# A change to a kernel

A Trainium2 kernel in Tile for eight cores. Each change is traced through the code before it is run; then its result is given, and at the end why.

## The inputs

From the reference program:

~~~python
D_MODEL = 2048
BATCH = 1
SEQ = 256
DEPTH = 1
CHUNK = 64
Q_BLOCK = 128
CONV_WIDTH = D_MODEL // 2
ATTN_WIDTH = D_MODEL - CONV_WIDTH
CONV_KERNEL = 31
N_HEADS = 8
V_HEAD_DIM = ATTN_WIDTH // N_HEADS
QK_HEAD_DIM = V_HEAD_DIM // 2
D_FF = 5632
N_MOD = 9
IN_WIDTH = 2 * CONV_WIDTH + 3 * ATTN_WIDTH
EPS = 1e-6
NEG_INF = -1e30
kernel_name = 'hybrid_conformer_diffattn_macaron_block'
_drawn_inputs = setup_float32
def setup_float32(seed: int = 0) -> dict:
    key = jax.random.key(0)
    ks = jax.random.split(key, 26)
    f32 = jnp.float32
    D, L = D_MODEL, DEPTH
    def nrm(k, shape, std):
        return jax.random.normal(k, shape, f32) * std
    return {
        'x': nrm(ks[0], (BATCH, SEQ, D), 1.0),
        'c': nrm(ks[1], (BATCH, D), 1.0),
        'w_ada': nrm(ks[2], (L, D, N_MOD * D), 0.5 * D ** -0.5),
        'b_ada': nrm(ks[3], (L, N_MOD * D), 0.01),
        'g_pre': 1.0 + nrm(ks[4], (L, 3, D), 0.02),
        'g_post': 1.0 + nrm(ks[5], (L, 3, D), 0.02),
        'w_ffn1_gate': nrm(ks[6], (L, D, D_FF), D ** -0.5),
        'w_ffn1_up': nrm(ks[7], (L, D, D_FF), D ** -0.5),
        'w_ffn1_down': nrm(ks[8], (L, D_FF, D), D_FF ** -0.5),
        'w_in': nrm(ks[9], (L, D, IN_WIDTH), D ** -0.5),
        'b_in_conv': nrm(ks[10], (L, 2 * CONV_WIDTH), 0.02),
        'w_dw': nrm(ks[11], (L, CONV_KERNEL, CONV_WIDTH), CONV_KERNEL ** -0.5),
        'b_dw': nrm(ks[12], (L, CONV_WIDTH), 0.02),
        'conv_ln_g': 1.0 + nrm(ks[13], (L, CONV_WIDTH), 0.02),
        'conv_ln_b': nrm(ks[14], (L, CONV_WIDTH), 0.02),
        'lam_q1': nrm(ks[15], (L, QK_HEAD_DIM), 0.1),
        'lam_k1': nrm(ks[16], (L, QK_HEAD_DIM), 0.1),
        'lam_q2': nrm(ks[17], (L, QK_HEAD_DIM), 0.1),
        'lam_k2': nrm(ks[18], (L, QK_HEAD_DIM), 0.1),
        'subln_g': 1.0 + nrm(ks[19], (L, V_HEAD_DIM), 0.02),
        'w_out': nrm(ks[20], (L, CONV_WIDTH + ATTN_WIDTH, D), (CONV_WIDTH + ATTN_WIDTH) ** -0.5),
        'w_ffn2_gate': nrm(ks[21], (L, D, D_FF), D ** -0.5),
        'w_ffn2_up': nrm(ks[22], (L, D, D_FF), D ** -0.5),
        'w_ffn2_down': nrm(ks[23], (L, D_FF, D), D_FF ** -0.5),
    }
def setup_float32(seed=0):
    import zlib
    import numpy as np
    out = dict(_drawn_inputs(seed))
    spreads = {}
    factors = {'b_ada': 3.969,
     'g_pre': 6.218,
     'g_post': 7.78,
     'b_in_conv': 22.445,
     'b_dw': 8.0,
     'conv_ln_g': 36.788,
     'conv_ln_b': 37.711,
     'lam_q1': 4.996,
     'lam_k1': 6.773,
     'lam_q2': 5.318,
     'lam_k2': 8.0,
     'subln_g': 34.344}
    for name, (base, spread) in spreads.items():
        noise = np.random.default_rng([zlib.crc32(name.encode()), seed]).standard_normal(out[name].shape)
        drawn = base * np.exp(spread * noise) if base else spread * noise
        out[name] = __import__('jax').numpy.asarray(drawn.astype(out[name].dtype))
    for name, factor in factors.items():
        out[name] = (out[name] * factor).astype(out[name].dtype)
    return out
def setup_inputs():
    return {k: jnp.asarray(v).astype(jnp.bfloat16) for k, v in setup_float32(0).items()}
~~~

## The kernel

This version passes the check below.

~~~python
import numpy as np
import concourse.bass as bass
import concourse.tile as tile
from concourse import mybir
from concourse.masks import make_identity
BF = mybir.dt.bfloat16
F16 = mybir.dt.float16
F32 = mybir.dt.float32
I32 = mybir.dt.int32
AF = mybir.ActivationFunctionType
ALU = mybir.AluOpType
AX = mybir.AxisListType
GROUPS = [list(range(8))]
ALL8 = ("core_a", "core_b", "hbm")
D = 2048
KT = 16
SEQ = 256
FF = 704
EPS = 1e-6
NEG = -1e30
NH = 2
TG = SEQ // NH
TO = TG // 8
LAM_INIT = 0.8 - 0.6
LEAD = 6
def input_shard_spec():
    return {
        "c": (None, ALL8),
        "w_ada": (None, ALL8, None),
        "w_ffn1_gate": (None, None, ALL8),
        "w_ffn1_up": (None, None, ALL8),
        "w_ffn1_down": (None, ALL8, None),
        "w_ffn2_gate": (None, None, ALL8),
        "w_ffn2_up": (None, None, ALL8),
        "w_ffn2_down": (None, ALL8, None),
        "w_dw": (None, None, ALL8),
        "b_dw": (None, ALL8),
        "conv_ln_g": (None, ALL8),
        "conv_ln_b": (None, ALL8),
    }
def kernel(tc: tile.TileContext, ins: dict, outs: list) -> None:
    import contextlib
    nc = tc.nc
    pid = nc.partition_id()
    ET = mybir.EngineType
    with contextlib.ExitStack() as es:
        es.enter_context(nc.allow_low_precision("bf16 operands"))
        es.enter_context(nc.allow_non_contiguous_dma(reason="small vectors"))
        es.enter_context(tc.manual_schedule(engines={ET.PE, ET.Activation, ET.DVE, ET.Pool, ET.SP}))
        _body(tc, nc, es, pid, ins, outs[0])
def _body(tc, nc, es, pid, ins, out):
    cp = es.enter_context(tc.sbuf_pool(name="const", bufs=1))
    wgu = es.enter_context(tc.sbuf_pool(name="wgu", bufs=16))
    wdp = es.enter_context(tc.sbuf_pool(name="wdp", bufs=5))
    wap = es.enter_context(tc.sbuf_pool(name="wap", bufs=3))
    wk = es.enter_context(tc.sbuf_pool(name="work", bufs=1))
    wk2 = es.enter_context(tc.sbuf_pool(name="work2", bufs=2))
    pmm = es.enter_context(tc.psum_pool(name="pmm", bufs=6))
    pst = es.enter_context(tc.psum_pool(name="pst", bufs=2))
    def mmps():
        return pmm.tile([128, 512], F32, name="mm")
    def stps():
        return pst.tile([128, 512], F32, name="st")
    def trps(dt=BF):
        return pst.tile([128, 1024], dt, name="tr", tag="st")
    INFLIGHT = [3200]
    loads = []
    def sync_dep(a, b, why):
        tc.add_manual_dep(a.ins, b.ins.name,
                          mybir.DependencyInfo(mybir.DependencyClass.Sync, mybir.DependencyReason.DATA), reason=why)
    def load(dst, src, n, after=None):
        i = nc.sync.dma_start(out=dst, in_=src)
        t = n * 3.03
        for p, d in reversed(loads):
            t += d
            if t > INFLIGHT[0]:
                sync_dep(i, p, "bounded DMA queue")
                break
        if after is not None:
            sync_dep(i, after, "exchange first")
        loads.append((i, n * 3.03))
    ada_w = {}
    def load_ada(i):
        t = wap.tile([128, 2, D], BF, name="ada")
        for j in range(2):
            for q in range(2):
                load(t[:, j, q * 1024:(q + 1) * 1024],
                     ins["w_ada"][0, j * 128:(j + 1) * 128, i * D + q * 1024:i * D + (q + 1) * 1024], 262)
        ada_w[i] = t
    def load_gu(l):
        res = []
        for kt in range(KT):
            t = wgu.tile([128, 2, FF], BF, name="gu")
            for a, n in enumerate(("gate", "up")):
                load(t[:, a, :], ins[f"w_ffn{l}_{n}"][0, kt * 128:(kt + 1) * 128, :], 180, pend0[2] if l == 1 and kt == 0 else None)
            res.append(t)
            if l == 1 and kt == 0:
                load_x(1)
        return res
    wd_tail = cp.tile([128, D], BF, name="wd_tail")
    def load_d(l):
        res = [wdp.tile([128, D], BF, name="wd") for _ in range(5)] + [wd_tail]
        for q in range(2):
            for i in range(6):
                n = 128 if i < 5 else 64
                load(res[i][0:n, q * 1024:(q + 1) * 1024], ins[f"w_ffn{l}_down"][0, i * 128:i * 128 + n, q * 1024:(q + 1) * 1024], 2 * n)
        return res
    stc = cp.tile([2, 128], BF, name="stc")
    nc.sync.dma_start(out=stc[:], in_=ins["c"][0].rearrange("(j p) -> j p", p=128))
    load_ada(1)
    load_ada(0)
    xs = []
    xt = cp.tile([128, 2, D], BF, name="xt", tag="xt")
    def load_x(i, after=None):
        t = xt[:, i, :]
        for q in range(2):
            load(t[:, q * 1024:(q + 1) * 1024], ins["x"][0, i * 128:(i + 1) * 128, q * 1024:(q + 1) * 1024], 262, after)
        xs.append(t)
    load_x(0)
    nc.scalar.preload_act_table_set("natural_log_exp_and_others")
    stA = cp.tile([96, 128], BF, name="stA")
    nc.scalar.dma_start(out=stA[0:48, :], in_=ins["g_pre"][0].rearrange("l (k p) -> (l k) p", p=128))
    nc.scalar.dma_start(out=stA[48:96, :], in_=ins["g_post"][0].rearrange("l (k p) -> (l k) p", p=128))
    stB = cp.tile([128, 128], BF, name="stB")
    nc.scalar.dma_start(out=stB[:], in_=ins["b_ada"][0, 0:16384].rearrange("(k p) -> k p", p=128))
    stC = cp.tile([16, 128], BF, name="stC")
    nc.scalar.dma_start(out=stC[:], in_=ins["b_ada"][0, 16384:18432].rearrange("(k p) -> k p", p=128))
    ident = cp.tile([128, 128], BF, name="ident")
    make_identity(nc, ident[:])
    ones_d = cp.tile([128, 128], BF, name="ones_d")
    nc.vector.memset(ones_d[:], 1.0 / D)
    ones_v = cp.tile([128, 128], BF, name="ones_v")
    nc.vector.memset(ones_v[:], 1.0 / 128.0)
    ones_f = cp.tile([128, 128], F32, name="ones_f")
    nc.vector.memset(ones_f[:], 1.0)
    ones_c = cp.tile([128, 1], F32, name="ones_c")
    nc.vector.memset(ones_c[:], 1.0 / 1024.0)
    nc.vector.memset(wd_tail[64:128, :], 0.0)
    sg = cp.tile([128, 6, TG], F32, name="sg")
    nc.vector.memset(sg[64:128, 5, :], 0.0)
    at = []
    for g in range(NH):
        t = cp.tile([128, 6, TG], BF, name=f"at{g}")
        nc.vector.memset(t[64:128, 5, :], 0.0)
        at.append(t)
    epsv = cp.tile([128, 1], F32, name="epsv")
    nc.vector.memset(epsv[:], EPS)
    def rstd_of(ms, n, name, scale=1.0):
        y = wk2.tile([128, n], F32, name=f"ny_{name}")
        nc.scalar.activation(y[:], ms, AF.Ln, bias=epsv[:, 0:1], scale=scale)
        nc.scalar.activation(y[:], y[:], AF.Exp, scale=-0.5)
        return y
    def sigmoid_in(dst, src, bias=0.0):
        nc.vector.tensor_scalar(dst, src, bias, -44.0, ALU.add, ALU.max)
    def sigmoid_out(dst):
        nc.scalar.activation(dst, dst, AF.Exp, scale=-1.0)
        nc.scalar.activation(dst, dst, AF.Ln, bias=1.0)
        nc.scalar.activation(dst, dst, AF.Exp, scale=-1.0)
    def sigmoid(dst, src, bias=0.0):
        sigmoid_in(dst, src, bias)
        sigmoid_out(dst)
    ps = trps()
    nc.tensor.transpose(ps[:, 0:2], stc[:, :], ident[0:2, 0:2])
    cT = cp.tile([128, 2, 2], BF, name="cT")
    cth = cp.tile([128, 2], F32, name="cth")
    sigmoid(cth[:], ps[:, 0:2])
    nc.vector.tensor_mul(cth[:], cth[:], ps[:, 0:2])
    nc.vector.tensor_copy(cT[:, :, 0], cth[:])
    nc.vector.tensor_sub(cT[:, :, 1], cth[:], cT[:, :, 0])
    NV = 37
    stD = cp.tile([NV, 128], BF, name="stD")
    table = np.zeros((8, 128, TO + 1), np.float32)
    for r in range(8):
        table[r, r * TO:(r + 1) * TO, 0:TO] = np.eye(TO)
        table[r, :, TO] = -(2.0 ** -(r + 1.0))
    table_d = nc.inline_tensor(table.reshape(8 * 128, TO + 1), name="per_core")
    tablet = cp.tile([128, TO + 1], F32, name="tablet")
    nc.scalar.dma_start(out=tablet[:], in_=table_d[bass.ds(pid * 128, 128), :])
    nslope = tablet[:, TO:TO + 1]
    nc.scalar.dma_start(out=stD[0:31, :], in_=ins["w_dw"][0])
    nc.scalar.dma_start(out=stD[31:32, :], in_=ins["b_dw"][:, :])
    nc.scalar.dma_start(out=stD[32:33, :], in_=ins["conv_ln_g"][:, :])
    nc.scalar.dma_start(out=stD[33:34, :], in_=ins["conv_ln_b"][:, :])
    nc.scalar.dma_start(out=stD[34:35, :], in_=ins["subln_g"][:, :])
    nc.scalar.dma_start(out=stD[35:37, :], in_=ins["b_in_conv"][0].rearrange("(a c) -> a c", a=2)[:, bass.ds(pid * 128, 128)])
    gpp = cp.tile([128, 96], F32, name="gpp")
    bada = cp.tile([128, 144], F32, name="bada")
    ps = trps()
    nc.tensor.transpose(ps[:, 0:96], stA[:, :], ident[0:96, 0:96])
    nc.vector.tensor_copy(gpp[:], ps[:, 0:96])
    ps = trps()
    nc.tensor.transpose(ps[:, 0:128], stB[:, :], ident[:, :])
    nc.tensor.transpose(ps[:, 128:144], stC[:, :], ident[0:16, 0:16])
    nc.vector.tensor_copy(bada[:], ps[:, 0:144])
    mod, ada_rec = {}, {}
    class Stage:
        def __init__(self, name, outs, n):
            self.cm = tc.collective(replica_groups=GROUPS, shared_outs=outs, sems=n, stream=name)
            self.cc = self.cm.__enter__()
            self.free = list(self.cc.sems)
        def send(self, dst, src, **kw):
            sem = self.free.pop(0)
            inc = self.cc.remote_dma_broadcast_einops(dst, src, remote_sem=sem, **kw)
            self.cc.wait_inc(sem, inc, acquire=[dst])
            return self.cc.last_trigger
        def close(self):
            assert not self.free
            self.cm.__exit__(None, None, None)
    def ada_buf(ids):
        return cp.tile([128, 8, len(ids) * 16], F32, name=f"adar{ids[0]}")
    def rr_bufs():
        return [wk.tile([128, 2, 8, 8 * TO], BF, name=f"rr{g}") for g in range(NH)]
    def ada_send(st, ids, rec):
        n = len(ids)
        part = cp.tile([128, n * 16], F32, name=f"adap{ids[0]}")
        ps = stps()
        for a, i in enumerate(ids):
            w = ada_w[i]
            for m in range(16):
                for j in range(2):
                    nc.tensor.matmul(ps[:, (a * 16 + m) * 2:(a * 16 + m) * 2 + 2], lhsT=w[:, j, m * 128:(m + 1) * 128],
                                     rhs=cT[:, j, :], start=j == 0, stop=j == 1)
        red = nc.vector.tensor_reduce(part[:], ps[:, 0:n * 32].rearrange("p (f u) -> p f u", u=2), AX.X, ALU.add)
        st.send(rec[:], part[:], repeat="R p f -> S p R f")
        return ids, rec, red
    def ada_recv(pending):
        ids, rec, _ = pending
        n = len(ids)
        res = cp.tile([128, n * 16], F32, name=f"adas{ids[0]}")
        nc.vector.tensor_reduce(res[:], rec[:].rearrange("p r f -> p f r"), AX.X, ALU.add)
        for a, i in enumerate(ids):
            m = cp.tile([128, 16], F32, name=f"mod{i}")
            nc.vector.tensor_add(m[:], res[:, a * 16:(a + 1) * 16], bada[:, i * 16:(i + 1) * 16])
            mod[i] = m
    def scale_vec(i, l):
        t = cp.tile([128, 16], F32, name=f"A{l}")
        nc.vector.scalar_tensor_tensor(t[:], mod[i][:], 1.0, gpp[:, l * 16:(l + 1) * 16], ALU.add, ALU.mult)
        return t
    def gate_vec(i, l, f):
        t = cp.tile([128, 16], F32, name=f"G{l}")
        nc.vector.scalar_tensor_tensor(t[:], mod[i][:], f, gpp[:, 48 + l * 16:48 + (l + 1) * 16], ALU.mult, ALU.mult)
        return t
    h1 = cp.tile([128, KT, SEQ], F16, name="h1", tag="h1")
    def x_stats(i):
        junk = wk.tile([128, D], BF, name="junk", tag=f"rr{i}")
        ss = wk2.tile([128, 1], F32, name="ss")
        nc.scalar.activation(junk[:], xs[i], AF.Square, accum_out=ss[:])
        return rstd_of(ss[:], 1, "x", scale=1.0 / D)
    def x_diag(r):
        dg = wk2.tile([128, 128], F16, name="dg")
        nc.vector.tensor_scalar(dg[:], ident[:], r[:, 0:1], None, ALU.mult)
        return dg
    def x_mod(i, dg, q):
        ps = mmps() if i or q < 3 else stps()
        for k in range(4):
            kt = q * 4 + k
            nc.tensor.matmul(ps[:, k * 128:(k + 1) * 128], lhsT=xs[i][:, kt * 128:(kt + 1) * 128], rhs=dg[:], start=True, stop=True)
        yield
        for k in range(4):
            kt = q * 4 + k
            dst = h1[:, kt, i * 128:(i + 1) * 128]
            if (q % 2 if i else q == 3):
                nc.scalar.activation(dst, ps[:, k * 128:(k + 1) * 128], AF.Identity, bias=S1[:, kt:kt + 1], scale=A1[:, kt:kt + 1])
            else:
                nc.vector.tensor_scalar(dst, ps[:, k * 128:(k + 1) * 128], A1[:, kt:kt + 1], S1[:, kt:kt + 1], ALU.mult, ALU.add)
        yield
    rec = ada_buf([1, 0])
    st = Stage("s0", [rec[:]], 1)
    pend0 = ada_send(st, [1, 0], rec)
    st.close()
    dg0 = x_diag(x_stats(0))
    xm = [x_mod(0, dg0, q) for q in range(4)]
    for q in range(4):
        next(xm[q])
    wg1 = load_gu(1)
    r1 = x_stats(1)
    ada_recv(pend0)
    A1 = scale_vec(1, 0)
    S1 = mod[0]
    for q in range(4):
        next(xm[q])
    dg1 = x_diag(r1)
    load_ada(2)
    wd1 = load_d(1)
    load_ada(4)
    load_ada(3)
    def gu_tiles():
        return [mmps() for _ in range(3)]
    def gu_step(wg, pts, h, g, kt):
        for i in range(5):
            for a in range(2):
                c = (i % 2) * 256 + a * 128
                nc.tensor.matmul(pts[i // 2][:, c:c + 128], lhsT=wg[kt][:, a, i * 128:(i + 1) * 128], rhs=h(kt, g),
                                 start=kt == 0 and c == 0, stop=kt == KT - 1, skip_group_check=True)
    def gu_tail(wg, pts, h, g):
        for kt in range(KT):
            for a in range(2):
                nc.tensor.matmul(pts[2][64 * a:64 * a + 64, 256:384], lhsT=wg[kt][:, a, 640:704], rhs=h(kt, g),
                                 start=False, stop=kt == KT - 1, skip_group_check=True)
    def swiglu(pts, g):
        v = [p[:].rearrange("p (i a t) -> p i a t", i=2, a=2) for p in pts]
        parts = [(128, 0, 2, v[0][:, :, 0, :], v[0][:, :, 1, :]), (128, 2, 2, v[1][:, :, 0, :], v[1][:, :, 1, :]),
                 (128, 4, 1, v[2][:, 0:1, 0, :], v[2][:, 0:1, 1, :]),
                 (64, 5, 1, pts[2][0:64, 256:384].unsqueeze(1), pts[2][64:128, 256:384].unsqueeze(1))]
        for h in range(2):
            for q, i, n, gate, up in parts[2 * h:2 * h + 2]:
                nc.vector.tensor_scalar(sg[0:q, i:i + n, :], gate, -44.0, None, ALU.max)
            t = sg[:, 0:4, :] if h == 0 else sg[:, 4:6, :]
            nc.scalar.activation(t, t, AF.Exp, scale=-1.0)
            nc.scalar.activation(t, t, AF.Ln, bias=1.0)
            nc.scalar.activation(t, t, AF.Exp, scale=-1.0)
        yield
        for h in range(2):
            for q, i, n, gate, up in parts[2 * h:2 * h + 2]:
                nc.vector.tensor_mul(sg[0:q, i:i + n, :], sg[0:q, i:i + n, :], gate)
                nc.vector.tensor_mul(at[g][0:q, i:i + n, :], sg[0:q, i:i + n, :], up)
            yield
    def down(wd, g):
        def contract(ps, m):
            for i in range(6):
                nc.tensor.matmul(ps, lhsT=wd[i][:, m * 128:(m + 1) * 128], rhs=at[g][:, i, :], start=i == 0, stop=i == 5)
        return contract
    def scatter(st, rec, contract, g):
        for c in range(2):
            snd = wk2.tile([128, 8, 8, TO], BF, name=f"snd{g}")
            for b in range(2):
                ps = mmps()
                for mm in range(4):
                    contract(ps[:, mm * 128:(mm + 1) * 128], c * 8 + b * 4 + mm)
                    if mm == 1:
                        yield
                src = ps[:].rearrange("p (m s t) -> p s m t", m=4, s=8)
                if b:
                    nc.scalar.copy(snd[:, :, 4 * b:4 * b + 4], src)
                else:
                    nc.vector.tensor_copy(snd[:, :, 4 * b:4 * b + 4], src)
                    yield
            st.send(rec[:, c], snd[:].rearrange("p s m t -> p s (m t)"), rearrange="R p S f -> S p R f")
            yield
    def bt(v):
        return v[:].unsqueeze(2).to_broadcast([128, KT, TO])
    def bk(v):
        return v[:].unsqueeze(1).to_broadcast([128, KT, TO])
    def mean_sq(src_sq):
        ps = stps()
        for kt in range(KT):
            nc.tensor.matmul(ps[:, 0:TO], lhsT=ones_d[:], rhs=src_sq[:, kt, :], start=kt == 0, stop=kt == KT - 1)
        return rstd_of(ps[:, 0:TO], TO, "t")
    xres = []
    xfs = {}
    def residual(rec, g, G, last=False):
        yps = stps()
        for c in range(2):
            for r in range(8):
                nc.tensor.matmul(yps[:, c * 8 * TO:(c + 1) * 8 * TO], lhsT=ident[:], rhs=rec[:, c, r, :], start=r == 0, stop=r == 7)
        y3 = yps[:, 0:KT * TO].rearrange("p (k t) -> p k t", t=TO)
        sq = wk2.tile([128, KT, TO], BF, name="sq")
        nc.scalar.activation(sq[:], y3, AF.Square)
        t1 = wk2.tile([128, KT, TO], F32, name="t1")
        nc.vector.tensor_mul(t1[:], y3, bt(G))
        yield
        r = mean_sq(sq)
        nc.vector.tensor_mul(t1[:], t1[:], bk(r))
        if last:
            xfs[g] = wk2.tile([128, KT, TO], BF, name="xf")
            nc.vector.tensor_add(xfs[g][:], xres[g][:], t1[:])
        else:
            nc.vector.tensor_add(xres[g][:], xres[g][:], t1[:])
        yield
    def mod_later(i):
        return lambda: mod[i]
    def next_h(st, hr, hout, g, A, S):
        xr = xres[g]
        sq = wk2.tile([128, KT, TO], BF, name="sq")
        nc.scalar.activation(sq[:], xr[:], AF.Square)
        t1 = wk2.tile([128, KT, TO], F32, name="t1")
        nc.vector.tensor_mul(t1[:], xr[:], bt(A))
        yield
        r = mean_sq(sq)
        nc.vector.tensor_mul(t1[:], t1[:], bk(r))
        hs = wk2.tile([128, KT, TO], F16, name="hs")
        nc.vector.tensor_add(hs[:], t1[:], bt(S() if callable(S) else S))
        for c in range(2):
            st.send(hr[:, c], hs[:, c * 8:(c + 1) * 8, :].rearrange("p k t -> p (k t)"), repeat="R p f -> S p R f")
        v = hr[:].rearrange("p c r (k t) -> p c k r t", t=TO)
        hout[g] = lambda kt: v[:, kt // 8, kt % 8]
        yield
    def chain(*gens):
        for x in gens:
            yield from x
    def step(gen, n=1):
        for _ in range(n):
            next(gen, None)
    def drain(gen):
        for _ in gen:
            pass
    def middle_prep():
        sel = cp.tile([128, TO], BF, name="sel")
        nc.vector.tensor_copy(sel[:], tablet[:, 0:TO])
        for g in range(NH):
            xr = cp.tile([128, KT, TO], F32, name=f"xr{g}")
            ps = stps()
            for kt in range(KT):
                nc.tensor.matmul(ps[:, kt * TO:(kt + 1) * TO], lhsT=xs[g][:, kt * 128:(kt + 1) * 128], rhs=sel[:], start=True, stop=True)
            nc.vector.tensor_copy(xr[:], ps[:, 0:KT * TO].rearrange("p (k t) -> p k t", t=TO))
            xres.append(xr)
        biasm = cp.tile([128, 2, 256], F32, name="biasm")
        nc.gpsimd.iota(biasm[:], pattern=[[128, 2], [-1, 256]], base=0, channel_multiplier=1,
                       allow_small_or_imprecise_dtypes=True)
        nc.scalar.activation(biasm[:], biasm[:], AF.Abs)
        nc.vector.tensor_scalar(biasm[:], biasm[:], nslope, None, ALU.mult)
        nc.vector.memset(biasm[0:64, 0, 64:256], NEG)
        nc.vector.memset(biasm[0:64, 1, 192:256], NEG)
        ps = trps()
        nc.tensor.transpose(ps[:, 0:NV], stD[:, :], ident[0:NV, 0:NV])
        svec = cp.tile([128, NV], F32, name="svec")
        nc.vector.tensor_copy(svec[:], ps[:, 0:NV])
        v_wdw, v_bdw, v_lng, v_lnb = svec[:, 0:31], svec[:, 31:32], svec[:, 32:33], svec[:, 33:34]
        v_bina, v_bing = svec[:, 35:36], svec[:, 36:37]
        v_sub = cp.tile([128, 1], F32, name="v_sub")
        nc.vector.tensor_scalar(v_sub[:], svec[:, 34:35], 1.0 - LAM_INIT, None, ALU.mult)
        lp = cp.tile([1, 2, 64], F32, name="lp")
        nc.vector.tensor_mul(lp[:], lamt[:, 0:4:2, :], lamt[:, 1:4:2, :])
        ls = cp.tile([1, 2], F32, name="ls")
        nc.vector.tensor_reduce(ls[:], lp[:], AX.X, ALU.add)
        nc.scalar.activation(ls[:], ls[:], AF.Exp)
        lam1 = cp.tile([1, 1], F32, name="lam1")
        nc.vector.tensor_sub(lam1[:], ls[:, 0:1], ls[:, 1:2])
        nc.vector.tensor_scalar(lam1[:], lam1[:], LAM_INIT, None, ALU.add)
        diag = cp.tile([128, 31, 128], BF, name="diag", tag="xt")
        for k in range(31):
            if k % 2:
                nc.scalar.mul(diag[:, k, :], ident[:], v_wdw[:, k:k + 1])
            else:
                nc.vector.tensor_scalar(diag[:, k, :], ident[:], v_wdw[:, k:k + 1], None, ALU.mult)
        return v_bdw, v_lng, v_lnb, v_bina, v_bing, v_sub, lam1, biasm, diag
    hh = lambda kt, g: h1[:, kt, g * TG:(g + 1) * TG]
    ptA = gu_tiles()
    for kt in range(LEAD):
        gu_step(wg1, ptA, hh, 0, kt)
        if kt >= LEAD - 2:
            for q in range(2):
                drain(x_mod(1, dg1, 2 * (kt - LEAD + 2) + q))
    lamt = cp.tile([1, 4, 64], BF, name="lamt")
    for i, n in enumerate(("lam_q1", "lam_k1", "lam_q2", "lam_k2")):
        nc.scalar.dma_start(out=lamt[:, i, :], in_=ins[n][:, :])
    ptB = None
    for kt in range(LEAD, KT):
        gu_step(wg1, ptA, hh, 0, kt)
        if kt == KT - 3:
            v_bdw, v_lng, v_lnb, v_bina, v_bing, v_sub, lam1, biasm, diag = middle_prep()
        if kt >= LEAD:
            if ptB is None:
                ptB = gu_tiles()
            gu_step(wg1, ptB, hh, 1, kt - LEAD)
    gu_tail(wg1, ptA, hh, 0)
    ps = stps()
    nc.tensor.matmul(ps[:, 0:1], lhsT=ones_f[0:1, :], rhs=lam1[:], start=True, stop=True)
    neglam = cp.tile([128, 1], F32, name="neglam")
    nc.vector.tensor_scalar(neglam[:], ps[:, 0:1], -1.0, None, ALU.mult)
    drain(swiglu(ptA, 0))
    w_in = cp.tile([128, KT, 640], BF, name="w_in", tag="w_in")
    def load_win(b):
        for q in range(4):
            load(w_in[:, q * 4:(q + 1) * 4, b * 128:(b + 1) * 128],
                 ins["w_in"][0, q * 512:(q + 1) * 512, bass.ds(pid * 128 + b * 1024, 128)].rearrange("(k p) c -> p k c", p=128), 240)
    lsr = [wk.tile([8, 256], F32, name=f"lsr{g}") for g in range(NH)]
    rec2, rec4, rec5 = ada_buf([2]), ada_buf([4, 3]), ada_buf([5])
    rr = rr_bufs()
    hr = [wk.tile([128, 2, 8, 8 * TO], F16, name=f"hr{g}") for g in range(NH)]
    st = Stage("s1", [t[:] for t in (rec2, rec4, rec5, *rr, *hr, lsr[0])], 12)
    for kt in range(KT - LEAD, KT):
        gu_step(wg1, ptB, hh, 1, kt)
        if kt == KT - 3:
            pend = ada_send(st, [2], rec2)
            load_ada(5)
            for b in (1, 0, 2):
                load_win(b)
    gu_tail(wg1, ptB, hh, 1)
    swB = swiglu(ptB, 1)
    step(swB)
    dA = scatter(st, rr[0], down(wd1, 0), 0)
    step(dA, 2)
    step(swB)
    step(dA, 2)
    drain(swB)
    drain(dA)
    ada_recv(pend)
    G1 = gate_vec(2, 0, 0.5)
    pend = ada_send(st, [4, 3], rec4)
    load_win(3)
    load_win(4)
    load_ada(7)
    w_o = cp.tile([128, 2, D], BF, name="w_o")
    for q in range(2):
        for b in range(2):
            load(w_o[:, b, q * 1024:(q + 1) * 1024], ins["w_out"][0, bass.ds(pid * 128 + b * 1024, 128), q * 1024:(q + 1) * 1024], 262)
    load_ada(6)
    INFLIGHT[0] = 1700
    wg2 = load_gu(2)
    dB = scatter(st, rr[1], down(wd1, 1), 1)
    step(dB, 3)
    RA = residual(rr[0], 0, G1)
    step(RA)
    ada_recv(pend)
    A2, S2 = scale_vec(4, 1), mod[3]
    h2 = {}
    RA = chain(RA, next_h(st, hr[0], h2, 0, A2, S2))
    step(dB)
    step(RA, 2)
    step(dB, 3)
    drain(RA)
    drain(dB)
    pend5 = ada_send(st, [5], rec5)
    RB = chain(residual(rr[1], 1, G1), next_h(st, hr[1], h2, 1, A2, S2))
    vpad = cp.tile([128, 30 + SEQ], BF, name="vpad")
    nc.vector.memset(vpad[:, 0:30], 0.0)
    qT = cp.tile([128, SEQ], F16, name="qT")
    kT = cp.tile([128, SEQ], F16, name="kT")
    vT = cp.tile([128, SEQ], BF, name="vT")
    v_tok = cp.tile([128, 2, 128], BF, name="v_tok")
    def proj(ps, b, g):
        for kt in range(KT):
            nc.tensor.matmul(ps, lhsT=w_in[:, kt, b * 128:(b + 1) * 128], rhs=h2[g](kt), start=kt == 0, stop=kt == KT - 1)
    def conv_path(lnr, g):
        ps = mmps()
        proj(ps[:, 0:128], 1, g)
        th = wk.tile([128, 2, TG], F32, name="th")
        sigmoid(th[:, 0, :], ps[:, 0:128], bias=v_bing)
        yield
        ps = mmps()
        proj(ps[:, 0:128], 0, g)
        nc.vector.scalar_tensor_tensor(vpad[:, 30 + g * TG:30 + (g + 1) * TG], ps[:, 0:128], v_bina, th[:, 0, :], ALU.add, ALU.mult)
        yield
        pc = mmps()
        for k in range(31):
            nc.tensor.matmul(pc[:, 0:TG], lhsT=diag[:, k, :], rhs=vpad[:, k + g * TG:k + (g + 1) * TG], start=k == 0, stop=k == 30)
        cv = wk.tile([128, 2, TG], F32, name=f"cv{g}")
        nc.scalar.activation(cv[:, 1, :], pc[:, 0:TG], AF.Square, bias=v_bdw)
        nc.vector.tensor_scalar(cv[:, 0, :], pc[:, 0:TG], v_bdw, None, ALU.add)
        yield
        ps = stps()
        nc.tensor.matmul(ps[0:1, 0:256], lhsT=ones_c[:, 0:1], rhs=cv[:].rearrange("p a t -> p (a t)"), start=True, stop=True)
        lst = wk.tile([1, 256], F32, name=f"lst{g}")
        nc.scalar.copy(lst[:], ps[0:1, 0:256])
        lns[g].send(lsr[g][:], lst[:], repeat="R p f -> S (R p) f")
        yield
        ps = stps()
        nc.tensor.matmul(ps[:, 0:256], lhsT=ones_f[0:8, :], rhs=lsr[g][:], start=True, stop=True)
        msq = wk.tile([128, TG], F32, name="msq")
        nc.scalar.activation(msq[:], ps[:, 0:TG], AF.Square)
        cn = wk.tile([128, TG], F32, name="cn")
        nc.vector.tensor_sub(cn[:], cv[:, 0, :], ps[:, 0:TG])
        nc.vector.tensor_sub(msq[:], ps[:, TG:256], msq[:])
        nc.vector.tensor_scalar(msq[:], msq[:], 0.0, None, ALU.max)
        yield
        r = rstd_of(msq[:], TG, "o")
        nc.vector.scalar_tensor_tensor(cn[:], cn[:], v_lng, r[:], ALU.mult, ALU.mult)
        th = wk.tile([128, 2, TG], F32, name="th")
        sigmoid_in(th[:, 0, :], cn[:], bias=v_lnb)
        yield
        sigmoid_out(th[:, 0, :])
        ycv = wk.tile([128, TG], BF, name=f"ycv{g}")
        nc.vector.scalar_tensor_tensor(ycv[:], cn[:], v_lnb, th[:, 0, :], ALU.add, ALU.mult)
        lnr[g] = ycv
        yield
    def attn_path(res, g):
        tok = slice(g * TG, (g + 1) * TG)
        nk = TG * (g + 1)
        ps = mmps()
        proj(ps[:, 0:128], 2, g)
        nc.scalar.copy(qT[:, tok], ps[:, 0:128])
        yield
        ps = mmps()
        proj(ps[:, 0:128], 3, g)
        nc.vector.tensor_copy(kT[:, tok], ps[:, 0:128])
        yield
        ps = mmps()
        proj(ps[:, 0:128], 4, g)
        nc.scalar.copy(vT[:, tok], ps[:, 0:128])
        yield
        s = wk2.tile([128, 2, 256], F32, name="s")
        for m in range(2):
            sp = mmps()
            nc.tensor.matmul(sp[:, 0:nk], lhsT=qT[64 * m:64 * m + 64, tok], rhs=kT[64 * m:64 * m + 64, 0:nk], start=True, stop=True)
            nc.vector.scalar_tensor_tensor(s[:, m, 0:nk], sp[:, 0:nk], 0.125, biasm[:, g, 0:nk], ALU.mult, ALU.add)
        pt = trps()
        nc.tensor.transpose(pt[:, 0:128], vT[:, tok], ident[:])
        nc.scalar.copy(v_tok[:, g, :], pt[:, 0:128])
        nmx = wk2.tile([128, 2], F32, name="nmx")
        nc.vector.tensor_reduce(nmx[:], s[:, :, 0:nk], AX.X, ALU.max, negate=True)
        yield
        sm = wk2.tile([128, 2], F32, name="sm")
        for m in range(2):
            nc.scalar.activation(s[:, m, 0:nk], s[:, m, 0:nk], AF.Exp, bias=nmx[:, m:m + 1], accum_out=sm[:, m:m + 1])
        yield
        rs = wk2.tile([128, 2], F32, name="rs")
        nc.vector.reciprocal(rs[:], sm[:])
        nc.vector.tensor_mul(rs[:, 1:2], rs[:, 1:2], neglam[:])
        nc.vector.tensor_scalar(s[:, 1, 0:nk], s[:, 1, 0:nk], rs[:, 1:2], None, ALU.mult)
        ab = wk.tile([128, 256], BF, name="ab")
        nc.vector.scalar_tensor_tensor(ab[:, 0:nk], s[:, 0, 0:nk], rs[:, 0:1], s[:, 1, 0:nk], ALU.mult, ALU.add)
        yield
        pt = trps()
        for kb in range(g + 1):
            nc.tensor.transpose(pt[:, kb * 128:(kb + 1) * 128], ab[:, kb * 128:(kb + 1) * 128], ident[:])
        aT = wk.tile([128, 256], BF, name="aT")
        nc.scalar.copy(aT[:, 0:nk], pt[:, 0:nk])
        yield
        po = mmps()
        for kb in range(g + 1):
            nc.tensor.matmul(po[:, 0:128], lhsT=v_tok[:, kb, :], rhs=aT[:, kb * 128:(kb + 1) * 128], start=kb == 0, stop=kb == g)
        sqo = wk2.tile([128, TG], BF, name="sqo")
        nc.scalar.activation(sqo[:], po[:, 0:128], AF.Square)
        yield
        ps = stps()
        nc.tensor.matmul(ps[:, 0:TG], lhsT=ones_v[:], rhs=sqo[:], start=True, stop=True)
        r = rstd_of(ps[:, 0:TG], TG, "o")
        yat = wk.tile([128, TG], BF, name=f"yat{g}")
        nc.vector.scalar_tensor_tensor(yat[:], po[:, 0:128], v_sub[:, 0:1], r[:], ALU.mult, ALU.mult)
        res[g] = yat
        yield
    ycs, yas = {}, {}
    st2 = []
    lns = [st]
    def mix(g):
        def con_o(ps, m):
            nc.tensor.matmul(ps, lhsT=w_o[:, 1, m * 128:(m + 1) * 128], rhs=yas[g][:], start=True, stop=False)
            nc.tensor.matmul(ps, lhsT=w_o[:, 0, m * 128:(m + 1) * 128], rhs=ycs[g][:], start=False, stop=True)
        return scatter(st2[0], rr2[g], con_o, g)
    cA, aA = conv_path(ycs, 0), attn_path(yas, 0)
    cB, aB = conv_path(ycs, 1), attn_path(yas, 1)
    h3 = {}
    def warm(n):
        ps = stps()
        for _ in range(n):
            nc.tensor.matmul(ps[:], lhsT=ident[:], rhs=diag[:, 0:4, :].rearrange("p a b -> p (a b)"), start=True, stop=True)
    warm(7)
    step(cA)
    step(cA)
    step(aA)
    step(cA)
    step(RB)
    step(cA)
    step(aA)
    step(RB, 1)
    step(aA)
    step(RB)
    step(cA)
    step(RB)
    st.close()
    rec7, rec6 = ada_buf([7]), ada_buf([6])
    rr2 = rr_bufs()
    hr2 = cp.tile([128, NH, 2, 8, 8 * TO], F16, name="hr2", tag="h1")
    s2 = Stage("s2", [rec6[:], rec7[:], rr2[0][:], rr2[1][:], lsr[1][:], hr2[:]], 11)
    st2.append(s2)
    lns.append(s2)
    step(aA)
    step(cA)
    pend7 = ada_send(s2, [7], rec7)
    warm(7)
    step(aA, 2)
    step(cA)
    step(aA)
    step(cB)
    step(aA)
    step(cB)
    step(aA)
    step(aB)
    oA = mix(0)
    drain(oA)
    step(aB)
    step(aB)
    step(aB)
    step(cB)
    step(aB, 2)
    ada_recv(pend5)
    ada_recv(pend7)
    G2, A3 = gate_vec(5, 1, 1.0), scale_vec(7, 2)
    RA = chain(residual(rr2[0], 0, G2))
    step(RA)
    step(cB)
    pend6 = ada_send(s2, [6], rec6)
    load_ada(8)
    wd2 = load_d(2)
    step(aB)
    step(RA)
    RA = next_h(s2, hr2[:, 0], h3, 0, A3, mod_later(6))
    step(RA)
    step(aB)
    step(cB)
    ada_recv(pend6)
    step(RA)
    step(cB, 2)
    step(aB)
    oB = mix(1)
    drain(oB)
    S3 = mod[6]
    RB = chain(residual(rr2[1], 1, G2), next_h(s2, hr2[:, 1], h3, 1, A3, mod_later(6)))
    h3f = lambda kt, g: h3[g](kt)
    ptA = gu_tiles()
    for kt in range(KT):
        gu_step(wg2, ptA, h3f, 0, kt)
        if kt in (5, 6, 10):
            step(RB, 2 if kt == 6 else 1)
    drain(RB)
    st2[0].close()
    frs = cp.tile([128, NH, D], BF, name="frs", tag="w_in")
    rec8 = ada_buf([8])
    rr3 = rr_bufs()
    st3 = Stage("s3", [rec8[:], rr3[0][:], rr3[1][:], frs[:]], 9)
    gu_tail(wg2, ptA, h3f, 0)
    drain(swiglu(ptA, 0))
    ptB = gu_tiles()
    for kt in range(KT):
        gu_step(wg2, ptB, h3f, 1, kt)
        if kt == 3:
            pend8 = ada_send(st3, [8], rec8)
    gu_tail(wg2, ptB, h3f, 1)
    swB = swiglu(ptB, 1)
    step(swB)
    dA = scatter(st3, rr3[0], down(wd2, 0), 0)
    step(dA, 2)
    step(swB)
    step(dA, 2)
    drain(swB)
    drain(dA)
    ada_recv(pend8)
    G3 = gate_vec(8, 2, 0.5)
    def finish(g):
        xf = xfs[g]
        ps = trps()
        for q in range(2):
            nc.tensor.transpose(ps[:, q * 128:(q + 1) * 128], xf[:, q * 8:(q + 1) * 8, :].rearrange("p k t -> p (k t)"), ident[:])
        fo = wk2.tile([128, 2, 128], BF, name="fo")
        nc.vector.tensor_copy(fo[:], ps[:, 0:256].rearrange("p (h d) -> p h d", h=2))
        fr = frs[:, g, :]
        for q in range(2):
            st3.send(fr[:, q * 1024:(q + 1) * 1024], fo[:, q, :], repeat="R (k t) d -> S (R t) (k d)", sizes=dict(k=8, t=TO))
        for q in range(2):
            nc.sync.dma_start(out=out[0, g * TG:(g + 1) * TG, q * 1024:(q + 1) * 1024], in_=fr[:, q * 1024:(q + 1) * 1024])
        yield
    dB = scatter(st3, rr3[1], down(wd2, 1), 1)
    step(dB, 3)
    RA = residual(rr3[0], 0, G3, last=True)
    step(RA)
    step(dB)
    step(RA)
    step(dB, 3)
    drain(dB)
    drain(finish(0))
    drain(chain(residual(rr3[1], 1, G3, last=True), finish(1)))
    st3.close()
~~~

## The check

Each version is built for the chip and then run in the instruction-level simulator with its race detector on. The run must end, and the outputs must be finite and agree with the reference within bounds. A version can fail by a data race, a semaphore race, a deadlock, NaN or inf, wrong values, a read of memory that it has not written, or a refusal by the build. The simulator fills memory that was never written with NaN and refuses most reads of bytes that still belong to an earlier tile. Tile gives a tile its slot at its first write; tiles of one tag take their slots in the order in which the code first writes them, while other ready work may be reordered; a deadlock over slots is found when the kernel is built. The race detector takes semaphore waits and drains, with what follows from them, as order. Queue order serves between TensorE's matmuls and transposes, except in the row-tile case below; on another engine it does not order a compute instruction's write after an earlier compute instruction's read, whatever the distance. It also counts as data races, when nothing orders them, two engines on one PSUM bank and 32-partition quadrant, reads included; two matmuls from different row tiles of one tiling mode into one bank and quadrant; and two Pool instructions in which different Q7 cores both read or both write the same 16 partitions, the cores being counted from each operand's start partition. A wait on an engine's compute instruction covers its earlier compute instructions. Most reads of SBUF or PSUM bytes last written under another tensor's name are refused, padding included.

## Change 1, to the kernel above

~~~diff
--- before.py
+++ after.py
@@ -638,15 +638,13 @@
     warm(7)
     step(cA)
     step(cA)
-    step(aA)
+    step(RB)
     step(cA)
     step(RB)
+    step(RB)
+    step(aA)
     step(cA)
     step(aA)
-    step(RB, 1)
-    step(aA)
-    step(RB)
-    step(cA)
     step(RB)
     st.close()
     rec7, rec6 = ada_buf([7]), ada_buf([6])
@@ -655,54 +653,59 @@
     s2 = Stage("s2", [rec6[:], rec7[:], rr2[0][:], rr2[1][:], lsr[1][:], hr2[:]], 11)
     st2.append(s2)
     lns.append(s2)
+    ada_recv(pend5)
+    G2 = gate_vec(5, 1, 1.0)
+    step(aA)
     step(aA)
     step(cA)
+    step(aA)
+    step(cA)
+    step(aA)
+    step(cB)
+    step(cA)
+    step(cB)
     pend7 = ada_send(s2, [7], rec7)
-    warm(7)
-    step(aA, 2)
-    step(cA)
-    step(aA)
-    step(cB)
-    step(aA)
-    step(cB)
+    step(aA)
+    step(aB)
+    step(aA)
     step(aA)
     step(aB)
     oA = mix(0)
     drain(oA)
-    step(aB)
-    step(aB)
-    step(aB)
     step(cB)
-    step(aB, 2)
-    ada_recv(pend5)
     ada_recv(pend7)
-    G2, A3 = gate_vec(5, 1, 1.0), scale_vec(7, 2)
-    RA = chain(residual(rr2[0], 0, G2))
+    A3 = scale_vec(7, 2)
+    RA = residual(rr2[0], 0, G2)
     step(RA)
     step(cB)
+    step(aB)
+    step(RA)
     pend6 = ada_send(s2, [6], rec6)
     load_ada(8)
     wd2 = load_d(2)
     step(aB)
-    step(RA)
     RA = next_h(s2, hr2[:, 0], h3, 0, A3, mod_later(6))
     step(RA)
     step(aB)
     step(cB)
     ada_recv(pend6)
+    S3 = mod[6]
     step(RA)
-    step(cB, 2)
-    step(aB)
-    oB = mix(1)
-    drain(oB)
-    S3 = mod[6]
-    RB = chain(residual(rr2[1], 1, G2), next_h(s2, hr2[:, 1], h3, 1, A3, mod_later(6)))
+    step(aB)
+    step(cB)
+    step(aB)
+    step(cB)
+    step(aB)
+    step(aB)
+    RB = chain(residual(rr2[1], 1, G2), next_h(s2, hr2[:, 1], h3, 1, A3, S3))
     h3f = lambda kt, g: h3[g](kt)
     ptA = gu_tiles()
     for kt in range(KT):
         gu_step(wg2, ptA, h3f, 0, kt)
-        if kt in (5, 6, 10):
-            step(RB, 2 if kt == 6 else 1)
+        if kt == 1:
+            drain(mix(1))
+        if kt in (6, 7, 10):
+            step(RB, 2 if kt == 7 else 1)
     drain(RB)
     st2[0].close()
     frs = cp.tile([128, NH, D], BF, name="frs", tag="w_in")
~~~

### Trace

1. Diff, in order.
 - Hunk 1, first part: before `st.close()` the order becomes cA, cA, RB, cA, RB, RB, aA, cA, aA, RB. It touches the s1 semaphores, `lsr[0]`, `hr[1]`, and the pools `pmm` and `pst`.
 - Hunk 2, head: `ada_recv(pend5)` and `G2` move up to just after stage s2 opens (`rec5`, `mod[5]`, tile `G1`). `warm(7)` goes. cA, aA, cB and aB are interleaved anew (tags `th`, `cn`, `msq`, `ab`, `aT`, `s`, `po`).
 - Hunk 2, middle: after `drain(oA)` there are fewer aB steps, `RA` loses its one-member `chain`, and `step(aB)` and `step(RA)` precede `pend6`.
 - Hunk 2, tail: `S3` is bound earlier, the rest of aB and cB comes before the FFN, `S3` replaces `mod_later(6)` for RB, `mix(1)` is drained at kt == 1, and RB steps at kt 6, 7, 10.

2. The yields of `conv_path` are needed for counting. Step 1 is the `v_bing` sigmoid into `th`. Step 2 is `vpad`. Step 3 is the convolution into `cv`. Step 4 is the `lsr` send. Step 5 is `msq`. Step 6 is rstd, a new `th` and `sigmoid_in`. Step 7 is `sigmoid_out` and `ycv`. `attn_path` has nine steps: q, k, v, scores, exp, `ab`, `aT`, `sqo`, `yat`. RB has four: two of `residual`, two of `next_h`.

3. Does stage s1 still use all its semaphores before `assert not self.free`? cA is stepped 4 times before the close, so `lns[g].send(lsr[g][:], ...)` with g = 0 runs while `lns` is `[st]`. RB is stepped 4 times, so both `hr[1]` sends run. The count is rec2, rec4, rec5 (3), scatters 2 x 2 (4), `hr` 2 x 2 (4), `lsr` (1), which is 12, equal to the declared 12. The assertion holds.

4. Does RB overtake its producer? `rr[1]` was sent by `drain(dB)`, well ahead of this hunk, and the send's `wait_inc(..., acquire=[dst])` covers the read. `h2[1]` is set at RB step 4, and cB first calls `proj` for g = 1 after that. Closed.

5. Is `rec5` readable at the new place? `ada_send(st, [5], rec5)` precedes RB. The move puts `ada_recv(pend5)` after `st.close()`, where the earlier version also had it, only sooner. `mod[5]` is written before `gate_vec(5, 1, 1.0)` reads it. This line is sound.

6. The aA count: 2 before the close, then 3 and 4, then 5, 6, 7, 8, 9 ahead of `oA = mix(0)`. `yas[0]` is therefore set at step 9. The cA count is 4, then 5, 6, 7, so `ycs[0]` is set too. The closures in `con_o` find both entries.

7. Now the single-slot tags under this order. `wk` is `tc.sbuf_pool(name="work", bufs=1)`, and `conv_path` asks twice for `th = wk.tile([128, 2, TG], F32, name="th")` with no other tag, for g = 0 and g = 1 alike. All four tiles share one slot. The order after s2 opens is: aA 3, aA 4, cA 5, aA 5, cA 6, aA 6, cB 1, cA 7, cB 2.

8. Trip by trip over that slot. cA 1 writes the first `th`, and its last reader is the `vpad` instruction of cA 2, so the slot comes free. cA 6 writes the second by `sigmoid_in(th[:, 0, :], cn[:], bias=v_lnb)` and yields; that tile still has its accessors `sigmoid_out(th[:, 0, :])` and the `ycv` instruction ahead of it, both in cA 7. cB 1 then runs `sigmoid(th[:, 0, :], ps[:, 0:128], bias=v_bing)`, whose `sigmoid_in` is the first write of the third `th`. It needs the slot that the second still holds. In the earlier order cA 7 came before cB 1, so this pair never overlapped.

9. Could cA 7 run ahead of the blocked write and free the slot? The kernel enters `tc.manual_schedule(engines={ET.PE, ET.Activation, ET.DVE, ET.Pool, ET.SP})`, which as printed leaves the order of all five engines to the code. On VectorE the `tensor_scalar` of cB 1 stands before the `scalar_tensor_tensor` of cA 7 that reads the second `th`. On ScalarE the three activations of cB 1 stand before those of `sigmoid_out` in cA 7, and they need the `tensor_scalar` of cB 1. The Trainium skill's PSUM page states that the ScalarE and VectorE queues are strict FIFO. So the cycle is: cB 1's write waits for the release of the second `th`; the release waits for cA 7; cA 7 waits behind cB 1 on both engines. Nothing outside the cycle frees the slot.

10. Do the other single-slot tags matter? `cn` and `msq` of cB are first written at cB 5, after cA 7. `ab` and `aT` of aB come at steps 6 and 7, after aA 8. `cv`, `lst`, `ycv` and `yat` carry g in their names. No second cycle appears there.

11. The later hunks. aB reaches 1, 2, then 3 before `pend6`, 4, 5, and four more to 9; cB reaches 3, 4, 5, 6, 7. So `ycs[1]` and `yas[1]` exist before `mix(1)`. At kt == 1, `ptA` holds three of six `pmm` slots, and `scatter` takes a slot per b and evacuates it, so it fits. The s2 count is rec7, rec6, four scatters, `lsr[1]`, four `hr2`: 11 of 11. RB is stepped 1 + 2 + 1 = 4 times, with its residual after `mix(1)`. `S3` is `mod[6]`, bound after `ada_recv(pend6)`, and is passed as `S2` was earlier.

12. Forecast: the slot cycle on `th` does not depend on timing, since it follows from the code order of cA 6, cB 1, cA 7 and `bufs=1`. It is met while the kernel is built, before any value, race or unwritten read could be judged. No rival fault was found. Deadlock is expected.

Verdict before the run: it deadlocks (chance of passing: 4 in 100).

### Result

The version deadlocked.

~~~text
concourse.bass_interp.DeadlockException: Deadlock detected!
Tile th_1822 (needed by I-1823, InstTensorScalarPtr from kernel.py::154) is waiting for a slot of tag 'th' (without tag= or offset=, a tile's tag is its name) of pool 'work' (bufs=1); all of that tag's slots are held by th_1797.
If the tiles on a line above must be live at the same time, raise bufs= for their tag or give some of them another tag.
Core 0, ins I-1824, InstActivation from kernel.py::156 deadlocked waiting for instruction I-1823, InstTensorScalarPtr from kernel.py::154 to complete in instruction I-1824
Core 0, ins I-1825, InstActivation from kernel.py::157 deadlocked waiting for instruction I-1824, InstActivation from kernel.py::156 to complete in instruction I-1825
Core 0, ins I-1826, InstActivation from kernel.py::158 deadlocked waiting for instruction I-1825, InstActivation from kernel.py::157 to complete in instruction I-1826
Core 0, ins I-1827, InstActivation from kernel.py::156 deadlocked waiting for instruction I-1826, InstActivation from kernel.py::158 to start in instruction I-1827
Core 0, ins I-1828, InstActivation from kernel.py::157 deadlocked waiting for instruction I-1827, InstActivation from kernel.py::156 to complete in instruction I-1828
Core 0, ins I-1829, InstActivation from kernel.py::158 deadlocked waiting for instruction I-1828, InstActivation from kernel.py::157 to complete in instruction I-1829
Core 0, ins I-1831, InstTensorScalarPtr from kernel.py::564 deadlocked waiting for instruction I-1829, InstActivation from kernel.py::158 to complete in instruction I-1831
Core 0, ins I-1831, InstTensorScalarPtr from kernel.py::564 deadlocked waiting for instruction I-1823, InstTensorScalarPtr from kernel.py::154 to start in instruction I-1831
Core 0, ins I-1849, InstTensorScalarPtr from kernel.py::533 deadlocked waiting for instruction I-1826, InstActivation from kernel.py::158 to complete in instruction I-1849
Core 0, ins I-1849, InstTensorScalarPtr from concourse/kernel
~~~

## Trying a fix

Steps 8 and 9 found this fault: I-1823 is the `sigmoid_in` write of cB 1 needing th_1822, th_1797 is the tile of cA 6, and I-1827 to I-1829 are its blocked `sigmoid_out` in cA 7. A repair must put cA 7 before cB 1.

~~~diff
--- before.py
+++ after.py
@@ -662,6 +662,6 @@
     step(cA)
     step(aA)
+    step(cA)
     step(cB)
-    step(cA)
     step(cB)
     pend7 = ada_send(s2, [7], rec7)
~~~

With the swap, both readers of the second `th` precede the write of the third, and cB 2 reads the third before cB 6 writes the fourth. No tile, send or step is added, so the counts stay 12 and 11 and the space is unchanged. What remains is a fault hidden by the build's deadlock: a race in the moved `ada_recv(pend5)`, the later read of `lsr[0]`, or `mix(1)` among the FFN matmuls. The recount shows none. Chance of passing: 90 in 100.

The patched version passed the check.

The run confirms that putting cA 7 before cB 1 removes the deadlock, and that none of the forecast's hidden faults shows in the check; the patched version was not run on a chip. The patch cures the fault and gives up only cB 1 ahead of cA 7. "A repair must put cA 7 before cB 1" is false: a separate tag for `th` per g in `conv_path` would break the cycle too, as the message's "give some of them another tag" suggests.

## Why change 1 failed

The rule that decides the case, that one tag has `bufs` slots and the next tile waits for the holder's release, comes from the message and the code: `wk` has `bufs=1`, and all four `th` tiles carry one name. Under the manual schedule the code's order decides whether that release can come. In the passing kernel cA's seventh step, which reads the second `th` for the last time, came before cB's first.

On a chip. The build stops while the instructions are being ordered, so no program exists and nothing reaches a chip.

The trace in hindsight. Step 8 decided it, and step 9 closed the cycle on VectorE and ScalarE; both hold. Step 9 took the meaning of `tc.manual_schedule` from its printed call alone; the message's "to start" lines bear it out. Step 1 wrongly lists `po` as a tag, for `po = mmps()` takes the tag `mm`. The recounts hold: 12 semaphores in s1, 11 in s2, seven yields in `conv_path`, nine in `attn_path`, four RB steps. The patched version keeps the other moved steps, which bears out, for this check, what steps 10 and 11 found on the other single-slot tags and on `mix(1)` at kt == 1.

To carry over. When steps of two generators on the same `bufs=1` pool are interleaved anew under a manual schedule, list for each tag not named by g the step that first writes a tile and the step that last uses it, and look for another generator's first write of that tag between them. Such a write deadlocks the build when a remaining use of the held tile stands behind it in an engine's order or depends on it through other instructions.
